# A change to a kernel

A Trainium2 kernel in raw Bass. Each change is traced through the code before it is run; then its result is given, and at the end why.

## The inputs

From the reference program:

~~~python
D_MODEL = 1024
BATCH = 1
SEQ = 512
DEPTH = 1
CHUNK = 64
QBLK = 128
N_HEADS_A = 4
HEAD_DIM_A = 64
V_DIM_A = 2 * HEAD_DIM_A
ATTN_WIDTH = N_HEADS_A * V_DIM_A
CONV_WIDTH = D_MODEL // 2
CONV_K = 31
N_REL_BUCKETS = 32
REL_MAX_DIST = 128
N_GROUPS = 8
EXPERTS_PER_GROUP = 8
N_EXPERTS = N_GROUPS * EXPERTS_PER_GROUP
TOP_K = 2
D_EXPERT = D_MODEL // 2
MOE_BLK = 128
EPS = 1e-6
Q_COLS = N_HEADS_A * 2 * HEAD_DIM_A
K_COLS = N_HEADS_A * 2 * HEAD_DIM_A
V_COLS = ATTN_WIDTH
GLU_COLS = 2 * CONV_WIDTH
GATE_COLS = 2 * D_MODEL
IN_COLS = Q_COLS + K_COLS + V_COLS + GLU_COLS + GATE_COLS
kernel_name = "hybrid_diffattn_conformer_hmoe_block"
_drawn_inputs = setup_inputs
def setup_inputs(seed: int = 0) -> dict:
    key = jax.random.key(seed)
    ks = jax.random.split(key, 26)
    def nrm(k, shape, scale):
        return jax.random.normal(k, shape, jnp.float32) * scale
    L, D = DEPTH, D_MODEL
    return {
        "x": nrm(ks[0], (BATCH, SEQ, D), 1.0),
        "w_in": nrm(ks[1], (L, D, IN_COLS), D ** -0.5),
        "lambda_q1": nrm(ks[2], (L, HEAD_DIM_A), 0.1),
        "lambda_k1": nrm(ks[3], (L, HEAD_DIM_A), 0.1),
        "lambda_q2": nrm(ks[4], (L, HEAD_DIM_A), 0.1),
        "lambda_k2": nrm(ks[5], (L, HEAD_DIM_A), 0.1),
        "g_subln": 1.0 + nrm(ks[6], (L, V_DIM_A), 0.02),
        "rel_bias": nrm(ks[7], (N_REL_BUCKETS, N_HEADS_A), 0.2),
        "w_attn_up": nrm(ks[8], (L, ATTN_WIDTH, D), ATTN_WIDTH ** -0.5),
        "w_dw": nrm(ks[9], (L, CONV_K, CONV_WIDTH), CONV_K ** -0.5),
        "b_dw": nrm(ks[10], (L, CONV_WIDTH), 0.02),
        "g_conv_ln": 1.0 + nrm(ks[11], (L, CONV_WIDTH), 0.02),
        "b_conv_ln": nrm(ks[12], (L, CONV_WIDTH), 0.02),
        "w_conv_pw2": nrm(ks[13], (L, CONV_WIDTH, D), CONV_WIDTH ** -0.5),
        "b_conv_pw2": nrm(ks[14], (L, D), 0.02),
        "w_out": nrm(ks[15], (L, D, D), D ** -0.5),
        "g_mix": 1.0 + nrm(ks[16], (L, D), 0.02),
        "g_ffn": 1.0 + nrm(ks[17], (L, D), 0.02),
        "w_router_group": nrm(ks[18], (L, D, N_GROUPS), D ** -0.5),
        "b_router_group": nrm(ks[19], (L, N_GROUPS), 0.01),
        "w_router_expert": nrm(ks[20], (L, D, N_EXPERTS), D ** -0.5),
        "b_router_expert": nrm(ks[21], (L, N_EXPERTS), 0.01),
        "w_exp_gate": nrm(ks[22], (L, N_EXPERTS, D, D_EXPERT), D ** -0.5),
        "w_exp_up": nrm(ks[23], (L, N_EXPERTS, D, D_EXPERT), D ** -0.5),
        "w_exp_down": nrm(ks[24], (L, N_EXPERTS, D_EXPERT, D), D_EXPERT ** -0.5),
        "g_final": 1.0 + nrm(ks[25], (D,), 0.02),
    }
def setup_inputs(seed=0):
    import zlib
    import numpy as np
    out = dict(_drawn_inputs(seed))
    spreads = {}
    factors = {'g_subln': 10.534,
     'g_conv_ln': 13.082,
     'b_conv_ln': 13.62,
     'b_conv_pw2': 10.194,
     'b_router_group': 25.118,
     'b_router_expert': 30.363,
     'g_final': 7.924,
     'lambda_k2': 2.728,
     'g_ffn': 5.582}
    for name, (base, spread) in spreads.items():
        noise = np.random.default_rng([zlib.crc32(name.encode()), seed]).standard_normal(out[name].shape)
        drawn = base * np.exp(spread * noise) if base else spread * noise
        out[name] = __import__('jax').numpy.asarray(drawn.astype(out[name].dtype))
    for name, factor in factors.items():
        out[name] = (out[name] * factor).astype(out[name].dtype)
    return out
~~~

## The kernel

This version passes the check below. Parts that the changes do not touch are left out, as marked.

~~~python
import math
from contextlib import ExitStack
import numpy as np
import concourse.bass as bass
from concourse import mybir
F32 = mybir.dt.float32
I32 = mybir.dt.int32
U32 = mybir.dt.uint32
F32R = mybir.dt.float32r
ALU = mybir.AluOpType
ACT = mybir.ActivationFunctionType
X = mybir.AxisListType.X
P = 128
SEQ, D = 512, 1024
T = SEQ // P
KD = D // P
CHUNK = 64
HEADS, HD, VD = 4, 64, 128
CW = 512
KC = CW // P
# ... lines 21 to 24 left out
NE = GROUPS * EPG
DE = 512
BLK = 32
NG = P // BLK
NBUF = 3
LEAD = NBUF
STATIC = 4096.0
MAXPOS = 162
ROUNDS = MAXPOS // NBUF
HEAVY = 21
SPACED = 8
QCOLS = D // NG
# ... lines 37 to 47 left out
VEC, NVEC = {}, 0
# ... lines 49 to 60 left out
def places():
# ... lines 62 to 158 left out
def conv_groups():
    done, groups = [0] * KC, []
# ... lines 161 to 173 left out
def block_kernel(nc, a, out):
# ... lines 175 to 177 left out
    with ExitStack() as ctx:
# ... lines 179 to 184 left out
        def ps(name, shape):
            return ctx.enter_context(nc.psum_tensor("ps_" + name, shape, F32))
        def sem(name):
            return ctx.enter_context(nc.semaphore(name))
# ... lines 189 to 223 left out
        def const(name, rows=P):
            at, w = CONST[name]
            return consts[0:rows, at:at + w]
        ident = const("ident")
# ... lines 228 to 241 left out
        xn = dense[:, 0:T * D].rearrange("p (t d) -> p t d", t=T)
# ... lines 243 to 255 left out
        def out_high(half, c, n=1):
            at = ((2048, 6144), (0, 4096))[half][c // 4] + c % 4 * NW
            return work_r[:, at:at + n * NW].rearrange("p (c n) -> p c n", n=NW)
        def out_weights(half):
            return w_o1 if half else ring[:, PLACE["o0"], :, :]
        def out_low(half):
            return w_o1_low if half else ring_r[:, PLACE["o0"], :, :]
        h2 = h2_sb[:, :, :].rearrange("p c s -> p (c s)").rearrange("p (t d) -> p t d", t=T)
# ... lines 264 to 268 left out
        onehot2 = working(2 * T * BLK).rearrange("p (t k s) -> p t k s", t=T, k=2)
        onehots = [working(T * BLK).rearrange("p (t s) -> p t s", t=T) for _ in range(NBUF)]
        rows_sb = working(QCOLS)
        hTb = working(QCOLS)
        gsig, act, actT = working(P), working(P), working(P)
        y_sb = [working(QCOLS) for _ in range(NBUF)]
        w_rows = [router_w[:, 0:SEQ], g_ffn[:, 0:SEQ], g_ffn[:, SEQ:2 * SEQ]]
        g_fin = weights[:, 0, 0:2, :].rearrange("p a n -> p (a n)")
        BUCKET = CONST["bucket"][0]
        NTABLE = MAXPOS + 3 * NE + 2
# ... lines 279 to 283 left out
        def h2T(t):
            return scratch[:, t * D:(t + 1) * D].rearrange("p (c s) -> p c s", s=P)
# ... lines 286 to 291 left out
        def late_temp(*shape, rows=P):
            return split_view(working(math.prod(shape))[0:rows], shape)
        NR = GROUPS + NE
        logits = split_view(g_ffn[:, 0:T * NR], (T, NR))
        sel = late_temp(T, GROUPS, EPG)
        hot_e = [split_view(onehot2.rearrange("p t k s -> p (t k s)"), (T, NE)), split_view(w_rows[2][:, 0:T * NE], (T, NE))]
        hot_sum = split_view(y_sb[1], (T, NE))
        hot_c = split_view(w_rows[2][:, T * NE:2 * T * NE], (T, NE))
# ... lines 300 to 306 stand in the diff
        ln_rstd = ps_oT
        conv_sum = [ps_s[:, 0, :], ps_s[:, 1, :], ps_t[:, :], ps_o[:, :]]
        ps_gu, ps_actT = bank[0], bank[0][:, 2 * P:]
        ps_rows, ps_hTb = bank[1], bank[1][:, QCOLS:]
        ps_y, ps_second = ps_s[:, 0, :], ps_s[:, 1, :]
# ... lines 312 to 319 stand in the diff
            return x[:, :, n * P:(n + 1) * P]
        in_const, in_const2, in_small, in_bcast = sem("in_const"), sem("in_const2"), sem("in_small"), sem("in_bcast")
        in_x = [sem(f"in_x{t}") for t in range(T)]
        in_ring = [sem(f"in_ring{i}") for i in range(NRING)]
# ... lines 324 to 330 left out
        x_sq_s, table_set = sem("x_sq_s"), sem("table_set")
# ... lines 332 to 361 left out
        w_ready, loop_w = sem("w_ready"), sem("loop_w")
        sums_begun, sums_done, sums_added = sem("sums_begun"), sem("sums_done"), sem("sums_added")
        in_w = [sem(f"in_w{i}") for i in range(3)]
        gu_done, down_done = sem("gu_done"), sem("down_done")
        hot_b, rows_done, rows_ready = sem("hot_b"), sem("rows_done"), sem("rows_ready")
        hTb_done, hTb_ready = sem("hTb_done"), sem("hTb_ready")
        gsig_ready, act_ready = sem("gsig_ready"), sem("act_ready")
        actT_done, actT_ready = sem("actT_done"), sem("actT_ready")
        y_ready = sem("y_ready")
        listed, place_free = sem("listed"), sem("place_free")
        loop_v = sem("loop_v")
        in_gfin = sem("in_gfin")
        z_ready, z_sq, z_rms, fin_ready, out_done = sem("z_ready"), sem("z_sq"), sem("z_rms"), sem("fin_ready"), sem("out_done")
        col = [0]
        def cols(n):
            col[0] += n
            assert col[0] <= 512
            return small[:, col[0] - n:col[0]]
        ssq, rms, rstd = cols(T), cols(T), cols(T)
# ... lines 381 to 384 left out
        ssq3, rms3, rstd3 = cols(T), cols(T), cols(T)
        wts = cols(2 * T)
        dest = cols(2 * T)
        def small_temp(*shape, rows=P):
            return split_view(cols(math.prod(shape))[0:rows], shape)
# ... lines 390 to 392 left out
        ekey, rank_e, eblk, expert_r, blocks, used = (small_temp(1, rows=NE) for _ in range(6))
        unused, first_pos, turn_lo, turn_hi, rounds, own_turns = (small_temp(1, rows=NE) for _ in range(6))
        load_no, load_next, free_after = (small_temp(1, rows=NE) for _ in range(3))
        own_hot, ecmp = small_temp(NBUF, rows=NE), small_temp(SEQ // BLK, rows=NE)
        first_of, rank_of, steps_of, pos_of, slot_of = (small_temp(2 * T) for _ in range(5))
        steps = hot_c.rearrange("p t e -> p (t e)")[:, 0:2 * T * (SEQ // BLK)].rearrange("p (j n) -> p j n", j=2 * T)
# ... lines 399 to 405 stand in the diff
        chunk_src = {
            "glu_b": w_in[:, :, OG + CW:OG + 2 * CW], "glu_a": w_in[:, :, OG:OG + CW],
            "q": w_in[:, :, OQ:OQ + NW], "k": w_in[:, :, OK:OK + NW], "v": w_in[:, :, OV:OV + NW],
# ... lines 409 to 414 left out
        def static_expert(n):
            return slice(NE - 1 - n, NE - n)
# ... lines 417 to 433 left out
        def bank_of(kind, m):
            return bank[AT[kind, m] % NBANK]
# ... lines 436 to 438 left out
        def _(sp):
# ... lines 440 to 442 left out
            for name, rows in VEC_ROWS:
                src = {"g_mix": "g_mix", "b_pw2": "b_conv_pw2", "b_dw": "b_dw", "g_ln": "g_conv_ln",
                       "b_ln": "b_conv_ln", "g_sub": "g_subln"}[name]
                sp.dma_start(rows29[at:at + rows, :], ap(src)[0].rearrange("(r p) -> r p", p=P)).then_inc(in_small, 16)
                at += rows
            sp.dma_start(taps_row, ap("w_dw")[0]).then_inc(in_small, 16)
            sp.dma_start(rb_sb[:, :], ap("rel_bias")).then_inc(in_small, 16)
            for n, name in enumerate(CHUNKS):
# ... lines 451 to 460 left out
                if name == "glu_b":
                    sp.dma_start(consts[:, P:], ap("consts")[:, P:]).then_inc(in_const2, 16)
                    for j, lam in enumerate(("lambda_q1", "lambda_k1", "lambda_q2", "lambda_k2")):
# ... lines 464 to 475 left out
            def load_third(base, i, e):
                at = slice(base + 2 * i, base + 2 * i + 2) if isinstance(base, int) else bass.ds(base + 2 * i, 2)
# ... lines 478 to 484 left out
            def load_first(n, i):
                if n:
                    sp.wait_ge(in_w[i], 16 * n)
                load_third(6 * n, i, slice(expert_of(n), expert_of(n) + 1))
            sp.wait_ge(scores_done, STEPS)
            sp.dma_start(w_o1, w_out[:, :, NW:D]).then_inc(in_o1, 16)
# ... lines 491 to 506 left out
            def load_values(n):
                e = sp.value_load(expert_at[0:1, bass.ds(n, 1)], min_val=0, max_val=NE - 1)
                base = sp.value_load(base_at[0:1, bass.ds(n, 1)], min_val=0, max_val=6 * (NBUF - 1))
                free = sp.value_load(free_at[0:1, bass.ds(n, 1)], min_val=1, max_val=MAXPOS)
                return bass.ds(e, 1), base, free
            def load_gate_up(n, e, base, free):
                sp.wait_ge(in_w[0], 16 * n)
                sp.wait_ge(gu_done, free)
                sp.sem_inc(place_free, 1)
# ... lines 516 to 520 left out
                sp.wait_ge(in_w[2], 16 * n)
                load_third(base, 2, e)
            n_loads = sp.value_load(loads_i, min_val=NBUF + 1, max_val=NE)
            with sp.Fori(NBUF, n_loads) as n:
# ... lines 525 to 535 stand in the diff
        def _(pool):
            pool.memset(pad[:, :, 0:TAPS - 1], 0.0).then_inc(pad_zero, 1)
            def split(n):
                name, j = PIECES[n]
# ... lines 540 to 549 left out
            for n in range(len(PIECES)):
# ... lines 551 to 554 left out
                if n == 3:
                    pool.wait_ge(bias_out, 16)
                    for h in range(HEADS):
                        row = bias_dram[h, 0:SEQ]
                        pool.dma_start(strip[:, h, :],
                                       bass.AP(tensor=row.tensor, offset=row.offset, ap=[[1, P], [1, SEQ]]))\
# ... lines 561 to 564 left out
            def wide_part(name, j, high, n, low):
                pool.wait_ge(high, n)
                at = slice(j * P, (j + 1) * P)
                pool.tensor_tensor(wide_low[name][:, :, at], chunk(name)[:, :, at], wide_high[name][:, :, at].bitcast(F32),
                                   ALU.subtract).then_inc(low, 1)
            def out_part(q):
                half, c = q // 4, q % 4 * 2
                pool.wait_ge(out_w_high, q + 1)
                pool.tensor_tensor(out_low(half)[:, c:c + 2, :], out_weights(half)[:, c:c + 2, :],
                                   out_high(half, c, 2).bitcast(F32), ALU.subtract).then_inc(out_w_low, 1)
# ... lines 575 to 590 left out
        def _(act_e):
            n_link = [0]
            def link(ins):
                n_link[0] += 1
                ins.then_inc(link_s, 1)
                act_e.wait_ge(link_s, n_link[0])
            act_e.dma_start(consts[:, 0:P], ap("consts")[:, 0:P]).then_inc(in_const, 16)
            act_e.wait_ge(eps_set, 1)
            act_e.activation(rms[:, 0:1], eps_col, ACT.Sqrt, bias=eps_col).then_inc(table_set, 1)
            act_e.wait_ge(table_set, 1)
            for t in range(T):
                if t % 2 == 0:
                    act_e.wait_ge(in_x[t + 1], 16)
                    act_e.activation(xn[:, t + 1, :], x[:, t + 1, :], ACT.Square, scale=D ** -0.5,
# ... lines 605 to 608 left out
                act_e.activation(rms[:, t:t + 1], ssq[:, t:t + 1], ACT.Sqrt, bias=eps_col).then_inc(x_rms, 1)
            def copy_bias():
                act_e.wait_ge(rb_done, 1)
                act_e.activation(scratch[0:HEADS, 0:512], ps_s[0:HEADS, 0, :], ACT.Copy).then_inc(rb_ready, 1)
                act_e.activation(scratch[0:HEADS, 512:640], ps_s[0:HEADS, 1, 0:P], ACT.Copy).then_inc(rb_ready, 1)
# ... lines 614 to 620 left out
            for c in range(KD):
                tile_ready(act_e, "xT", c)
                act_e.activation(hT[:, c, :], bank_of("xT", c)[:, :], ACT.Copy,
                                 scale=vec[:, VEC["g_mix"] + c:VEC["g_mix"] + c + 1]).then_inc(hT_high, 1)
# ... lines 625 to 654 left out
            def exps(s):
                act_e.wait_ge(max_ready, s + 1)
                n = P * (s % T + 1)
                for m in range(2):
                    j = 2 * (s % 2) + m
                    dst = ps_s[:, 1, 0:n] if m else e_sb[:, s % 2, 0:n]
                    act_e.activation(dst, ps_s[:, m, 0:n], ACT.Exp,
                                     bias=nmax[:, j:j + 1], accum_out=esum[:, 2 * s + m:2 * s + m + 1])\
# ... lines 663 to 669 left out
            def keep_o(s):
# ... lines 671 to 674 left out
                act_e.activation(osq_junk[:, s % 2, :], ps_o[:, 0:P], ACT.Square,
                                 scale=VD ** -0.5, accum_out=osq[:, s:s + 1]).then_inc(o_sq, 1)
            def silu(c):
                act_e.wait_ge(ln_ready, c + 1)
                act_e.activation(conv[:, c, :], conv[:, c, :], ACT.Silu,
                                 scale=vec[:, VEC["g_ln"] + c:VEC["g_ln"] + c + 1],
                                 bias=vec[:, VEC["b_ln"] + c:VEC["b_ln"] + c + 1]).then_inc(u_ready, 1)
            for s in range(STEPS + 1):
# ... lines 683 to 694 left out
                if s == 7:
                    for c in range(KC):
# ... lines 697 to 699 left out
                        act_e.activation(sq2[:, c % 2, :], conv[:, c, :], ACT.Square, scale=CW ** -0.5)\
                            .then_inc(sq_ready, 1)
                if s == 9:
                    tile_ready(act_e, "var", 0)
                    act_e.activation(ln, bank_of("var", 0)[:, :], ACT.Sqrt, bias=eps_col)\
# ... lines 705 to 708 left out
            act_e.activation(orms, osq, ACT.Sqrt, bias=eps_col).then_inc(o_rms, 1)
# ... lines 710 to 713 left out
            def wide_high_part(name, j, high):
                chunk_ready(act_e, name)
                at = slice(j * P, (j + 1) * P)
                act_e.activation(wide_high[name][:, :, at], chunk(name)[:, :, at], ACT.Copy).then_inc(high, 1)
            def out_high_part(q):
                half, c = q // 4, q % 4 * 2
                if half:
# ... lines 721 to 726 left out
                act_e.activation(out_high(half, c, 2), out_weights(half)[:, c:c + 2, :], ACT.Copy).then_inc(out_w_high, 1)
# ... lines 728 to 737 left out
            for h in range(HEADS):
                tile_ready(act_e, "oT", h)
                act_e.activation(oT_hi[:, h, :], bank_of("oT", h)[:, :], ACT.Copy, scale=gsub).then_inc(oT_high, 1)
# ... lines 741 to 761 left out
            for t in range(T):
                tile_out(act_e, "out", 2 * t)
                tile_out(act_e, "out", 2 * t + 1)
                act_e.activation(h2[:, t, :], x[:, t, :], ACT.Square, scale=D ** -0.5,
                                 accum_out=ssq2[:, t:t + 1]).then_inc(x2_sq, 1)
                act_e.wait_ge(x2_sq, t + 1)
                act_e.activation(rms2[:, t:t + 1], ssq2[:, t:t + 1], ACT.Sqrt, bias=eps_col).then_inc(x2_rms, 1)
# ... lines 769 to 777 left out
            act_e.activation(d_e, d_e, ACT.Exp).then_inc(e_exp, 1)
            def copy_rows(p):
                act_e.wait_ge(rows_done, p + 1)
                act_e.activation(rows_sb, ps_rows[:, 0:QCOLS], ACT.Copy).then_inc(rows_ready, 1)
# ... lines 782 to 794 stand in the diff
            rows_to_block(0)
            position(0, 0)
            position(1, 1)
            for done, banks, rows in ((d_done, ps_d, d_list), (w_done, ps_w, w_list)):
                for k in range(2):
                    act_e.wait_ge(done, k + 1)
# ... lines 801 to 816 stand in the diff
            def link(ins):
                n_link[0] += 1
                ins.then_inc(link_v, 1)
                dve.wait_ge(link_v, n_link[0])
            dve.memset(small[:, 511:512], EPS).then_inc(eps_set, 1)
            def square_x(t):
                dve.wait_ge(in_x[t], 16)
                dve.tensor_tensor_reduce(out=xn[:, t, :], in0=x[:, t, :], in1=x[:, t, :], scale=1.0 / D, scalar=0.0,
# ... lines 825 to 846 left out
            for j in range(2):
                dve.tensor_tensor_reduce(out=lam_in[:, 2 * j, :], in0=lam_in[:, 2 * j, :], in1=lam_in[:, 2 * j + 1, :],
                                         scale=1.0, scalar=0.0, op0=ALU.mult, op1=ALU.add,
# ... lines 850 to 883 left out
            def add_bias(s):
# ... lines 885 to 887 left out
                link(dve.tensor_tensor(
                    ps_s[:, :, 0:n], ps_s[:, :, 0:n],
                    strip[:, h, SEQ - n:SEQ].unsqueeze(1).to_broadcast([P, 2, n]), ALU.add))
                dve.tensor_reduce(nmax[:, 2 * (s % 2):2 * (s % 2) + 2], ps_s[:, :, 0:n], X, ALU.max, negate=True)\
                    .then_inc(max_ready, 1)
            def combine(s):
# ... lines 894 to 901 left out
                dve.scalar_tensor_tensor(out=a_sb[:, b, 0:n], in0=ps_s[:, 1, 0:n], scalar=eratio[:, b:b + 1],
# ... lines 903 to 972 left out
            for t in range(T):
                dve.wait_ge(in_x[t], 32)
                for half in range(2):
                    tile_ready(dve, "out", 2 * t + half)
                    xs = x[:, t, half * NW:(half + 1) * NW]
                    dve.tensor_tensor(xs, xs, bank_of("out", 2 * t + half)[:, :], ALU.add)\
                        .then_inc(copied("out", 2 * t + half), 1)
# ... lines 980 to 983 left out
                dve.scalar_tensor_tensor(out=h2[:, t, :].rearrange("p (c q) -> p c q", c=KD),
# ... lines 985 to 990 left out
            lg = ps_s[:, 0, 0:T * NR].rearrange("p (t n) -> p t n", n=NR)
# ... lines 992 to 1011 left out
            for k, hot in enumerate((hot_1, hot_2)):
# ... lines 1013 to 1015 left out
            pos8 = const("pos").unsqueeze(1).to_broadcast([P, 2 * T, BLK])
            pos4 = const("pos").unsqueeze(1).to_broadcast([P, T, BLK])
            ranks = ps_ranks[:, 0:T * NE].rearrange("p (t e) -> p t e", t=T)
            numbers, ones_e = const("block", NE), const("ones", NE)
            def static_places():
                at = slice(NE - NBUF, NE)
                link(dve.scalar_tensor_tensor(out=static_at, in0=hot_sum[:, :, at], scalar=STATIC, in1=ranks[:, :, at],
                                              op0=ALU.mult, op1=ALU.add))
            def static_onehot(p):
                pos = const("pos_static").unsqueeze(1).to_broadcast([P, T, BLK])
                dve.tensor_tensor(onehots[p], over(static_at[:, :, NBUF - 1 - p], BLK), pos,
                                  ALU.is_equal).then_inc(hot_b, 1)
            def rank_experts():
# ... lines 1029 to 1034 left out
                link(dve.tensor_scalar(ecmp, numbers[:, 0:SEQ // BLK], float(BLK), ps_t[0:NE, 0:1], ALU.mult, ALU.is_lt))
                dve.tensor_reduce(eblk, ecmp, X, ALU.add).then_inc(ranks_in, 1)
            def count_turns():
                dve.wait_ge(ranked, 1)
                link(dve.tensor_tensor(blocks, ps_tables[0:NE, 16:17], const("blocks_min", NE), ALU.max))
                link(dve.tensor_scalar(used, blocks, 1.0, None, ALU.min))
                link(dve.tensor_scalar(perm_t, ps_tables[0:NE, 128:128 + NE], const("opposite", NE), None, ALU.is_equal))
                link(dve.tensor_copy(expert_r, ps_tables[0:NE, 17:18]))
                dve.tensor_scalar(nblk_b, ones_e[:, 0:NE], blocks, None, ALU.mult).then_inc(nblk_ready, 1)
            def place_turns():
                link(dve.tensor_scalar(unused, used, -UNUSED, UNUSED, ALU.mult, ALU.add))
                dve.wait_ge(turns_done, 1)
                link(dve.tensor_reduce(rounds, ps_tables[0:NE, 0:NBUF], X, ALU.max))
                link(dve.tensor_tensor(own_hot, ps_tables[0:NE, 0:NBUF], const("class_of", NE), ALU.mult))
                link(dve.tensor_reduce(own_turns, own_hot, X, ALU.add))
                link(dve.tensor_scalar(own_turns, own_turns, -1.0, rounds, ALU.mult, ALU.add))
                link(dve.tensor_scalar(turn_lo, own_turns, const("movable", NE), ps_tables[0:NE, 8:9], ALU.mult, ALU.add))
# ... lines 1052 to 1055 left out
            def list_loads():
# ... lines 1057 to 1061 left out
                link(dve.tensor_scalar(order_cmp, ps_tables[0:NE, 192:192 + NE], first_pos, None, ALU.is_lt))
                link(dve.tensor_reduce(load_no, order_cmp, X, ALU.add))
                link(dve.tensor_scalar(load_next, load_no, 1.0, None, ALU.add))
                dve.tensor_scalar(load_hot, numbers[:, 0:NE], load_no, used, ALU.is_equal, ALU.mult).then_inc(tables_in, 1)
# ... lines 1066 to 1071 stand in the diff
                for k in range(2):
                    link(dve.tensor_tensor(hot_c, hot_e[k], ranks, ALU.mult))
                    link(dve.tensor_reduce(rank_of.rearrange("p (t k) -> p t k", k=2)[:, :, k], hot_c, X, ALU.add))
                    link(dve.tensor_tensor(hot_c, hot_e[k],
                                           ps_tables[:, 64:64 + NE].unsqueeze(1).to_broadcast([P, T, NE]), ALU.mult))
                    link(dve.tensor_reduce(first_of.rearrange("p (t k) -> p t k", k=2)[:, :, k], hot_c, X, ALU.add))
                link(dve.tensor_scalar(slot_of, rank_of, 1.0 / BLK, None, ALU.mult))
                link(dve.tensor_tensor(steps, over(slot_of, SEQ // BLK),
                                       const("block")[:, 0:SEQ // BLK].unsqueeze(1).to_broadcast([P, 2 * T, SEQ // BLK]),
# ... lines 1081 to 1085 left out
                link(dve.scalar_tensor_tensor(out=slot_of, in0=steps_of, scalar=-float(BLK), in1=rank_of,
                                              op0=ALU.mult, op1=ALU.add))
                link(dve.scalar_tensor_tensor(out=dest, in0=pos_of, scalar=float(BLK), in1=slot_of,
                                              op0=ALU.mult, op1=ALU.add))
                dve.tensor_scalar(dest, dest, -float(BLK * LEAD), None, ALU.add).then_inc(loop_v, 1)
# ... lines 1091 to 1098 left out
                link(dve.tensor_tensor(w_tk[:, :, 1], w_tk[:, :, 0], d_e, ALU.mult))
            def spread(rows, values, made):
                for k in range(2):
                    one = values.rearrange("p (t k) -> p t k", k=2)[:, :, k]
# ... lines 1103 to 1113 stand in the diff
                dve.wait_ge(loop_w, 3 * p + 1)
                dve.wait_ge(w_ready, p + 1)
                dve.scalar_tensor_tensor(out=w_rows[c], in0=d_list[:, 0, :], scalar=slot_at, in1=w_list[:, 0, :],
                                         op0=ALU.is_equal, op1=ALU.mult).then_inc(loop_w, 1)
                dve.scalar_tensor_tensor(out=ps_second, in0=d_list[:, 1, :], scalar=slot_at, in1=w_list[:, 1, :],
                                         op0=ALU.is_equal, op1=ALU.mult).then_inc(loop_w, 1)
                dve.wait_ge(loop_w, 3 * p + 3)
                dve.tensor_tensor(w_rows[c], w_rows[c], ps_second, ALU.add).then_inc(w_ready, 1)
                dve.tensor_scalar(slot_at, slot_at, float(BLK), None, ALU.add).then_inc(loop_w, 1)
            def add_half(number, half, banks):
                dve.wait_ge(sums_done, number)
                for g in range(NG):
                    rows = add_rows(2 * g + half)
                    ins = dve.tensor_tensor(rows, rows, banks[g].rearrange("p (t s) -> p t s", t=T), ALU.add)
                ins.then_inc(sums_added, 1)
            def gate_and_up(p):
                dve.wait_ge(gsig_ready, p + 1)
                dve.tensor_tensor(act, gsig, ps_gu[:, P:2 * P], ALU.mult).then_inc(act_ready, 1)
# ... lines 1132 to 1139 left out
            gate_and_up(0)
            list_loads()
            take_loads()
            place_rows()
            gate_and_up(1)
# ... lines 1145 to 1155 stand in the diff
            for p in range(LEAD):
# ... lines 1157 to 1183 stand in the diff
            def open_tile(kind, m):
                n = AT[kind, m]
                if n >= NBANK:
                    pe.wait_ge(bank_out[n % NBANK], n // NBANK)
                return bank[n % NBANK]
            def split_columns(kind, m, n):
# ... lines 1190 to 1197 left out
                for i, (w, rows) in enumerate(passes):
                    if n == 0 and i == 1:
                        pe.wait_ge(w_split, 1)
                    for c in range(KD):
# ... lines 1202 to 1205 left out
                        last = mm(dst[:, :], w[:, c, :], rows[:, c, :],
# ... lines 1207 to 1211 left out
            pe.transpose(dst[:, 0:NVEC], rows29, ident[0:NVEC, 0:NVEC])
            for c in range(KC):
                last = pe.transpose(dst[:, P + 32 * c:P + 32 * c + TAPS], taps_row[:, c * P:(c + 1) * P],
                                    ident[0:TAPS, 0:TAPS])
            last.then_inc(tile_done, 1)
            def bias_rows():
                pe.wait_ge(in_const2, 16)
                at, w = CONST["bucket"]
                mm(ps_s[0:HEADS, 0, :], rb_sb[:, :], consts[0:BUCKETS, at:at + SEQ], start=True, stop=True)
                mm(ps_s[0:HEADS, 1, 0:P], rb_sb[:, :], consts[0:BUCKETS, at + SEQ:at + w], start=True, stop=True)\
                    .then_inc(rb_done, 1)
            first = [open_tile("xT", c) for c in range(2)]
            for t in range(T):
                pe.wait_ge(xn_ready, t + 1)
                for c in range(2):
                    last = pe.transpose(first[c][:, t * P:(t + 1) * P], xn[:, t, c * P:(c + 1) * P], ident)
                    if t == T - 1:
                        last.then_inc(tile_done, 1)
            for c in range(2, KD):
                dst = open_tile("xT", c)
                for t in range(T):
                    last = pe.transpose(dst[:, t * P:(t + 1) * P], xn[:, t, c * P:(c + 1) * P], ident)
# ... lines 1234 to 1236 left out
            for n, (name, m) in enumerate(GLU):
                split_columns(name, m, n)
            pe.wait_ge(in_strip, 16 * HEADS)
            for h in range(HEADS):
                dst = open_tile("strip", h)
                mm(dst[:, :], const("flip"), strip[:, h, :], start=True, stop=True).then_inc(tile_done, 1)
# ... lines 1243 to 1246 left out
            for t in range(T):
                dst = open_tile("v", t)
                for i, (rows, w) in enumerate([(hT, w_high["v"]), (hT, w_low["v"]), (hT_low, w_high["v"])]):
                    for c in range(KD):
                        last = mm(dst[:, :], rows[:, c, t * P:(t + 1) * P], w[:, c, :],
                                  start=i + c == 0, stop=i == 2 and c == KD - 1)
                last.then_inc(tile_done, 1)
            def scores(s):
# ... lines 1255 to 1262 left out
                for m in range(2):
                    last = mm(ps_s[:, m, 0:n], qT[m * HD:(m + 1) * HD, h, i * P:(i + 1) * P],
                              kT[m * HD:(m + 1) * HD, h, 0:n], start=True, stop=True)
                last.then_inc(scores_done, 1)
            def transpose_a(s):
# ... lines 1268 to 1270 left out
                for j in range(s % T + 1):
                    last = pe.transpose(ps_t[:, j * P:(j + 1) * P], a_sb[:, s % 2, j * P:(j + 1) * P], ident)
# ... lines 1273 to 1354 left out
            def out_tile(t, half):
                dst = open_tile("out", 2 * t + half)
                rows = slice(t * P, (t + 1) * P)
                pe.wait_ge(out_w_high, 4 * half + 4)
# ... lines 1359 to 1362 left out
                pe.wait_ge(out_w_low, 4 * half + 4)
# ... lines 1364 to 1403 left out
            def gather(p, c):
                pe.wait_ge(hot_b, p + 1)
                for t in range(T):
                    for g in range(NG):
                        last = mm(ps_rows[g * BLK:(g + 1) * BLK, 0:QCOLS], onehots[c][:, t, :],
                                  h2[:, t, g * QCOLS:(g + 1) * QCOLS], start=t == 0, stop=t == T - 1)
                last.then_inc(rows_done, 1)
            def transpose_rows(p):
                pe.wait_ge(rows_ready, p + 1)
                for c in range(2):
                    last = pe.transpose(ps_hTb[:, c * P:(c + 1) * P], rows_sb[:, c * P:(c + 1) * P], ident)
                last.then_inc(hTb_done, 1)
            def gate_up(p, c, loads):
                pe.wait_ge(hTb_ready, p + 1)
                pe.wait_ge(in_w[0], 16 * loads)
                pe.wait_ge(in_w[1], 16 * loads)
                for r in range(KD):
                    rows = hTb[:, r % 2 * P + r // 2 * BLK:r % 2 * P + (r // 2 + 1) * BLK]
                    at = 6 * c + r // 4
                    for g in range(NG):
                        cols = slice(g // 2 * 256 + g % 2, g // 2 * 256 + 256, 2)
                        last = mm(ps_gu[g * BLK:(g + 1) * BLK, 0:2 * P].rearrange("p (a n) -> p a n", a=2),
                                  rows, weights[:, at:at + 3:2, r % 4, cols], start=r == 0, stop=r == KD - 1)
                last.then_inc(gu_done, 1)
            def transpose_act(p):
                pe.wait_ge(act_ready, p + 1)
                pe.transpose(ps_actT[:, 0:P], act, ident).then_inc(actT_done, 1)
            def down(p, c, loads):
                pe.wait_ge(actT_ready, p + 1)
                pe.wait_ge(in_w[2], 16 * loads)
                for k in range(NG):
                    for g in range(NG):
                        last = mm(ps_y[g * BLK:(g + 1) * BLK, 0:QCOLS], actT[:, k * BLK:(k + 1) * BLK],
                                  weights[:, 6 * c + 4 + k // 2, k % 2 * 2 + g // 2, g % 2 * QCOLS:(g % 2 + 1) * QCOLS],
                                  start=k == 0, stop=k == NG - 1)
                last.then_inc(down_done, 1)
            def rank_rows():
                pe.wait_ge(ranks_in, 1)
                mm(ps_tables[0:NE, 16:17], perm, eblk, start=True, stop=True)
                mm(ps_tables[0:NE, 17:18], perm, const("expert", NE), start=True, stop=True)
                mm(ps_tables[0:NE, 128:128 + NE], ones[0:NE, 0:NE], cmp, start=True, stop=True).then_inc(ranked, 1)
            def turns_of_classes():
                pe.wait_ge(nblk_ready, 1)
                mm(ps_tables[0:NE, 0:NBUF], nblk_b, const("class_of", NE), start=True, stop=True)
                mm(ps_tables[0:NE, 8:9], const("class_before", NE), blocks, start=True, stop=True).then_inc(turns_done, 1)
            def first_rows():
                pe.wait_ge(first_ready, 1)
                mm(ps_tables[:, 64:64 + NE], first_b, perm_t, start=True, stop=True)
                mm(ps_tables[0:NE, 192:192 + NE], first_b[:, 0:NE], ident[0:NE, 0:NE], start=True, stop=True)\
                    .then_inc(first_done, 1)
            def load_rows():
                pe.wait_ge(tables_in, 1)
                for n, column in enumerate((expert_r, const("base", NE), free_after)):
                    mm(ps_tables[0:1, 256 + n * NE:256 + (n + 1) * NE], column, load_hot, start=True, stop=True)
                mm(ps_tables[0:1, 256 + 3 * NE:257 + 3 * NE], rounds, ident[0:NE, 0:1], start=True, stop=True)
                mm(ps_tables[0:1, 257 + 3 * NE:258 + 3 * NE], used, ones[0:NE, 0:1], start=True, stop=True)
                mm(ps_loads[0:1, 0:MAXPOS], load_next, own, start=True, stop=True).then_inc(tables_done, 1)
            def spread_rows():
                for spread, done, banks, rows in ((d_spread, d_done, ps_d, d_list), (w_spread, w_done, ps_w, w_list)):
                    for k in range(2):
                        pe.wait_ge(spread, k + 1)
                        mm(banks[:, k, :], ones, rows[:, k, :], start=True, stop=True).then_inc(done, 1)
            def sum_experts(half, banks):
                for j in range(NBUF):
                    for g in range(NG):
                        rows = slice(g * BLK, (g + 1) * BLK)
                        last = mm(banks[g], y_sb[j][rows, half * P:(half + 1) * P], w_rows[j][rows, :],
                                  start=j == 0, stop=j == NBUF - 1)
                last.then_inc(sums_done, 1)
            def sum_round(n, half, banks):
                if half == 0:
                    pe.wait_ge(y_ready, NBUF * n)
                    pe.wait_ge(w_ready, NBUF * n + 1)
                pe.wait_ge(sums_added, 2 * n + half)
                pe.sem_inc(sums_begun, 1)
                sum_experts(half, banks)
            def lead(p):
                gate_up(p, p, p + 1)
                if p == 0:
                    turns_of_classes()
                gather(p + 1, (p + 1) % NBUF)
# ... lines 1485 to 1490 left out
                down(p, p, p + 1)
                if p == 1:
                    spread_rows()
            gather(0, 0)
            rank_rows()
            transpose_rows(0)
            for p in range(LEAD):
                lead(p)
# ... lines 1499 to 1525 stand in the diff
def kernel(**inputs):
    import concourse.bacc as bacc
    from concourse.bass_utils import run_bass_kernel_spmd
# ... lines 1529 to 1536 left out
    out = nc.dram_tensor("out_0", (1, SEQ, D), F32, kind="ExternalOutput").ap()
# ... lines 1538 to 1540 left out
~~~

## The check

Each version is built for the chip and then run in the instruction-level simulator with its race detector on. The run must end, and the outputs must be finite and agree with the reference within bounds. A version can fail by a data race, a semaphore race, a deadlock, NaN or inf, wrong values, a read of memory that it has not written, or a refusal by the build. The simulator fills memory that was never written with NaN and refuses most reads of bytes that still belong to an earlier tile. The race detector takes semaphore waits and drains, with what follows from them, as order. Queue order serves between TensorE's matmuls and transposes, except in the row-tile case below; on another engine it does not order a compute instruction's write after an earlier compute instruction's read, whatever the distance. It also counts as data races, when nothing orders them, two engines on one PSUM bank and 32-partition quadrant, reads included; two matmuls from different row tiles of one tiling mode into one bank and quadrant; and two Pool instructions in which different Q7 cores both read or both write the same 16 partitions, the cores being counted from each operand's start partition. A wait on an engine's compute instruction covers its earlier compute instructions. Most reads of SBUF or PSUM bytes last written under another tensor's name are refused, padding included.

## Change 1, to the kernel above

~~~diff
--- before.py
+++ after.py
@@ -300,7 +300,8 @@
         own, first_b = late_temp(MAXPOS, rows=NE), late_temp(P, rows=NE)
         row_key, cmp, perm, perm_t = (late_temp(NE, rows=NE) for _ in range(4))
         order_cmp, load_hot, nblk_b = (late_temp(NE, rows=NE) for _ in range(3))
-        pair_a, ps_s, pair_b, pair_c = (ps(name, [P, 2, 512]) for name in ("pair_a", "scores", "pair_b", "pair_c"))
+        ps_all = ps("all", [P, 8, 512])
+        pair_a, ps_s, pair_b, pair_c = (ps_all[:, 2 * n:2 * n + 2, :] for n in range(4))
         bank = [pair_a[:, 0, :], pair_a[:, 1, :], pair_b[:, 0, :]]
         ps_t, ps_o, ps_oT = pair_b[:, 1, :], pair_c[:, 0, :], pair_c[:, 1, :]
         e1_inverse = ps_s[:, 0, 0:1]
@@ -312,8 +313,13 @@
         ps_d, ps_w = pair_b, pair_c
         ps_tables, ps_ranks, ps_loads = ps_oT, ps_o, ps_t[:, 2 * P:]
         ps_add = [bank[2], ps_t, ps_o, ps_oT]
-        ps_last = [bank[0], bank[1], ps_y, ps_second]
-        pairs = [pair_a, ps_s, pair_b, pair_c]
+        LAST = (2, 3, 0, 1)
+        def columns_of(t, g):
+            return ps_all[:, t // 2 * 4 + g, t % 2 * QCOLS:(t % 2 + 1) * QCOLS]
+        def rows_of(t):
+            return ps_all[:, t // 2 * 4:t // 2 * 4 + 4, t % 2 * QCOLS:(t % 2 + 1) * QCOLS]
+        def by_group(rows):
+            return rows.rearrange("p (g n) -> p g n", g=NG)
         def xT_bank(n):
             return (pair_a, pair_b)[n // 2 % 2][:, n % 2, :]
         def add_rows(n):
@@ -399,7 +405,7 @@
         tables = consts[0:1, BUCKET:BUCKET + NTABLE].bitcast(I32)
         loads_at = tables[:, 0:MAXPOS]
         expert_at, base_at, free_at = (tables[:, MAXPOS + n * NE:MAXPOS + (n + 1) * NE] for n in range(3))
-        rounds_i, loads_i = (tables[:, MAXPOS + 3 * NE + n:MAXPOS + 3 * NE + n + 1] for n in range(2))
+        last_round, loads_i = (tables[:, MAXPOS + 3 * NE + n:MAXPOS + 3 * NE + n + 1] for n in range(2))
         eps_col = small[:, 511:512]
         w_in = ap("w_in")[0].rearrange("(c p) n -> p c n", p=P)
         OQ, OK, OV, OG = 0, 512, 1024, 1536
@@ -525,11 +531,11 @@
                 values = load_values(n)
                 load_gate_up(n, *values)
                 load_down(n, *values)
-            n_rounds = sp.value_load(rounds_i, min_val=3, max_val=ROUNDS)
-            sp.wait_ge(gu_done, NBUF * n_rounds)
+            last = sp.value_load(last_round, min_val=2, max_val=ROUNDS - 1)
+            sp.wait_ge(gu_done, NBUF * last + 1)
             sp.dma_start(g_fin, ap("g_final").partition_broadcast(P)).then_inc(in_gfin, 16)
-            for t in range(T):
-                sp.wait_ge(fin_ready, t + 1)
+            for n, t in enumerate(LAST):
+                sp.wait_ge(fin_ready, n + 1)
                 sp.dma_start(out[0, t * P:(t + 1) * P, :], x[:, t, :]).then_inc(out_done, 16)
             sp.wait_ge(out_done, 16 * T)
         @block.gpsimd
@@ -782,13 +788,17 @@
             def rows_to_block(p):
                 act_e.wait_ge(hTb_done, p + 1)
                 act_e.activation(hTb, ps_hTb[:, 0:QCOLS], ACT.Copy).then_inc(hTb_ready, 1)
-            def position(p, c):
+            def position(p, c, more=True):
                 act_e.wait_ge(gu_done, p + 1)
                 act_e.activation(gsig, ps_gu[:, 0:P], ACT.Silu).then_inc(gsig_ready, 1)
-                copy_rows(p + 1)
+                if more:
+                    copy_rows(p + 1)
                 act_e.wait_ge(actT_done, p + 1)
                 act_e.activation(actT, ps_actT[:, 0:P], ACT.Copy).then_inc(actT_ready, 1)
-                rows_to_block(p + 1)
+                if more:
+                    rows_to_block(p + 1)
+                else:
+                    act_e.activation(rms3[:, 0:1], eps_col, ACT.Sqrt, bias=eps_col).then_inc(table_set, 1)
                 act_e.wait_ge(down_done, p + 1)
                 act_e.activation(y_sb[c], ps_y[:, 0:QCOLS], ACT.Copy).then_inc(y_ready, 1)
             copy_rows(0)
@@ -801,16 +811,21 @@
                     act_e.activation(rows[:, k, :], banks[:, k, :], ACT.Copy).then_inc(list_ready, 1)
             position(2, 2)
             act_e.wait_ge(listed, 1)
-            n_rounds = act_e.value_load(rounds_i, min_val=3, max_val=ROUNDS)
-            with act_e.Fori(1, n_rounds) as r:
+            last = act_e.value_load(last_round, min_val=2, max_val=ROUNDS - 1)
+            with act_e.Fori(1, last) as r:
                 for c in range(NBUF):
                     position(NBUF * r + c, c)
-            for t in range(T):
-                act_e.wait_ge(z_ready, t + 1)
-                act_e.activation(h2[:, t, :], pairs[t][:, :, :].rearrange("p a n -> p (a n)"), ACT.Square, scale=D ** -0.5,
+            for c in range(NBUF):
+                position(NBUF * last + c, c, more=c < NBUF - 1)
+            def root(t):
+                act_e.activation(rms3[:, t:t + 1], ssq3[:, t:t + 1], ACT.Sqrt, bias=eps_col).then_inc(z_rms, 1)
+            act_e.wait_ge(table_set, 2)
+            for n, t in enumerate(LAST):
+                act_e.wait_ge(z_ready, n + 1)
+                act_e.activation(by_group(h2[:, t, :]), rows_of(t), ACT.Square, scale=D ** -0.5,
                                  accum_out=ssq3[:, t:t + 1]).then_inc(z_sq, 1)
-                act_e.wait_ge(z_sq, t + 1)
-                act_e.activation(rms3[:, t:t + 1], ssq3[:, t:t + 1], ACT.Sqrt, bias=eps_col).then_inc(z_rms, 1)
+                act_e.wait_ge(z_sq, n + 1)
+                root(t)
         @block.vector
         def _(dve):
             n_link = [0]
@@ -1066,6 +1081,7 @@
             def take_loads():
                 dve.wait_ge(tables_done, 1)
                 link(dve.tensor_copy(tables[:, MAXPOS:MAXPOS + 3 * NE + 2], ps_tables[0:1, 256:256 + 3 * NE + 2]))
+                link(dve.tensor_scalar(last_round, ps_tables[0:1, 256 + 3 * NE:257 + 3 * NE], -1.0, None, ALU.add))
                 link(dve.tensor_scalar(loads_at, ps_loads[0:1, 0:MAXPOS], 1.0, None, ALU.max))
                 dve.engine_nop().then_inc(listed, 1)
             def place_rows():
@@ -1103,11 +1119,11 @@
                     dve.tensor_tensor(rows[:, k, :].rearrange("p (t s) -> p t s", t=T), over(one, P),
                                       ident.unsqueeze(1).to_broadcast([P, T, P]), ALU.mult).then_inc(made, 1)
             hot_k = onehot2.rearrange("p t k s -> p (t k) s")
-            def next_onehot(c, n):
-                dve.wait_ge(loop_v, 2 * n + 1)
-                dve.wait_ge(hot_b, n + LEAD)
+            def next_onehot(c, p):
+                dve.wait_ge(loop_v, 2 * p + 1)
+                dve.wait_ge(hot_b, p + LEAD - 1)
                 dve.tensor_tensor(hot_k, over(dest, BLK), pos8, ALU.is_equal).then_inc(loop_v, 1)
-                dve.wait_ge(loop_v, 2 * n + 2)
+                dve.wait_ge(loop_v, 2 * p + 2)
                 dve.tensor_tensor(onehots[c], onehot2[:, :, 0, :], onehot2[:, :, 1, :], ALU.add).then_inc(hot_b, 1)
                 dve.tensor_scalar(dest, dest, -float(BLK), None, ALU.add).then_inc(loop_v, 1)
             def weigh_slots(p, c):
@@ -1145,11 +1161,12 @@
             dve.wait_ge(loop_v, 1)
             spread(d_list, dest, d_spread)
             dve.wait_ge(d_spread, 2)
-            next_onehot(0, 0)
+            dve.sem_inc(loop_v, 2)
+            next_onehot(0, 1)
             weigh_choices()
             spread(w_list, wts, w_spread)
             gate_and_up(2)
-            next_onehot(1, 1)
+            next_onehot(1, 2)
             dve.wait_ge(list_ready, 4)
             dve.sem_inc(loop_w, 1)
             dve.sem_inc(w_ready, 1)
@@ -1157,27 +1174,34 @@
                 weigh_slots(p, p)
             dve.wait_ge(xT_ready, 2 * T)
             dve.sem_inc(sums_added, 2)
-            n_rounds = dve.value_load(rounds_i, min_val=3, max_val=ROUNDS)
-            with dve.Fori(1, n_rounds) as r:
+            def add_sums(r):
+                add_half(2 * r, 0, ps_add)
+                add_half(2 * r + 1, 1, ps_add)
+            last = dve.value_load(last_round, min_val=2, max_val=ROUNDS - 1)
+            with dve.Fori(1, last) as r:
                 for c in range(NBUF):
                     p = NBUF * r + c
                     gate_and_up(p)
-                    next_onehot((c + 2) % NBUF, p - 1)
+                    next_onehot((c + 2) % NBUF, p)
                     if c == 0:
-                        add_half(2 * r, 0, ps_add)
-                        add_half(2 * r + 1, 1, ps_add)
+                        add_sums(r)
                     weigh_slots(p, c)
-            add_half(2 * n_rounds, 0, ps_add)
-            add_half(2 * n_rounds + 1, 1, ps_last)
-            def final_norm(t):
-                dve.wait_ge(z_rms, t + 1)
+            gate_and_up(NBUF * last)
+            next_onehot(2, NBUF * last)
+            add_sums(last)
+            weigh_slots(NBUF * last, 0)
+            gate_and_up(NBUF * last + 1)
+            weigh_slots(NBUF * last + 1, 1)
+            weigh_slots(NBUF * last + 2, 2)
+            gate_and_up(NBUF * last + 2)
+            def final_norm(n, t):
+                dve.wait_ge(z_rms, n + 1)
                 link(dve.reciprocal(rstd3[:, t:t + 1], rms3[:, t:t + 1]))
-                dve.scalar_tensor_tensor(out=x[:, t, :], in0=pairs[t][:, :, :].rearrange("p a n -> p (a n)"),
-                                         scalar=rstd3[:, t:t + 1], in1=g_fin,
+                dve.scalar_tensor_tensor(out=by_group(x[:, t, :]), in0=rows_of(t), scalar=rstd3[:, t:t + 1], in1=by_group(g_fin),
                                          op0=ALU.mult, op1=ALU.mult).then_inc(fin_ready, 1)
             dve.wait_ge(in_gfin, 16)
-            for t in range(T):
-                final_norm(t)
+            for n, t in enumerate(LAST):
+                final_norm(n, t)
         @block.tensor
         def _(pe):
             mm = pe.matmul
@@ -1499,27 +1523,60 @@
             pe.wait_ge(listed, 1)
             pe.wait_ge(list_ready, 4)
             pe.sem_inc(sums_done, 1)
-            n_rounds = pe.value_load(rounds_i, min_val=3, max_val=ROUNDS)
-            with pe.Fori(1, n_rounds) as r:
+            def position(r, c, more=True):
+                p = NBUF * r + c
+                loads = pe.value_load(loads_at[0:1, bass.ds(p, 1)], min_val=1, max_val=NE)
+                gate_up(p, c, loads)
+                if c == 0:
+                    sum_round(r, 0, ps_add)
+                if more:
+                    gather(p + 1, (c + 1) % NBUF)
+                transpose_act(p)
+                if more:
+                    transpose_rows(p + 1)
+                if c == 0:
+                    sum_round(r, 1, ps_add)
+                down(p, c, loads)
+            last = pe.value_load(last_round, min_val=2, max_val=ROUNDS - 1)
+            with pe.Fori(1, last) as r:
                 for c in range(NBUF):
-                    p = NBUF * r + c
-                    loads = pe.value_load(loads_at[0:1, bass.ds(p, 1)], min_val=1, max_val=NE)
-                    gate_up(p, c, loads)
-                    if c == 0:
-                        sum_round(r, 0, ps_add)
-                    gather(p + 1, (c + 1) % NBUF)
-                    transpose_act(p)
-                    transpose_rows(p + 1)
-                    if c == 0:
-                        sum_round(r, 1, ps_add)
-                    down(p, c, loads)
-            sum_round(n_rounds, 0, ps_add)
-            sum_experts(1, ps_last)
-            for t in range(T):
-                pe.wait_ge(sums_added, 2 * n_rounds + 2)
-                for c in range(KD):
-                    last = pe.transpose(pairs[t][:, c // 4, c % 4 * P:(c % 4 + 1) * P], x[:, t, c * P:(c + 1) * P], ident)
-                last.then_inc(z_ready, 1)
+                    position(r, c)
+            def turn_back(t, g):
+                for c in range(2 * g, 2 * g + 2):
+                    mm(columns_of(t, g)[:, c % 2 * P:(c % 2 + 1) * P], x[:, t, c * P:(c + 1) * P], ident,
+                       start=t % 2 + c % 2 == 0, stop=False)
+            def add_rows_of(c, t, groups):
+                for g in groups:
+                    rows = slice(g * BLK, (g + 1) * BLK)
+                    done = mm(columns_of(t, g), w_rows[c][rows, t * P:(t + 1) * P], y_sb[c][rows, :],
+                              start=False, stop=c == NBUF - 1 and t % 2 == 1)
+                return done
+            ALL, FREE, USED = range(NG), (1, 3), (0, 2)
+            position(last, 0)
+            position(last, 1)
+            pe.wait_ge(sums_added, 2 * last + 2)
+            pe.wait_ge(hTb_ready, NBUF * last + 3)
+            pe.wait_ge(w_ready, NBUF * last + 4)
+            pe.wait_ge(y_ready, NBUF * last + 2)
+            pe.sem_inc(sums_begun, 1)
+            for t, groups in ((2, ALL), (3, ALL), (0, FREE), (1, FREE)):
+                for g in groups:
+                    turn_back(t, g)
+            for c in range(2):
+                for t, groups in ((2, ALL), (3, ALL), (0, FREE), (1, FREE)):
+                    add_rows_of(c, t, groups)
+            position(last, 2, more=False)
+            turn_back(0, 0)
+            pe.wait_ge(y_ready, NBUF * last + 3)
+            pe.sem_inc(sums_begun, 1)
+            for t in (2, 3):
+                add_rows_of(2, t, ALL).then_inc(z_ready, 1)
+            for t in (0, 1):
+                for g in USED if t else (2,):
+                    turn_back(t, g)
+                for c in range(2):
+                    add_rows_of(c, t, USED)
+                add_rows_of(2, t, ALL).then_inc(z_ready, 1)
 _INS = ["x", "w_in", "lambda_q1", "lambda_k1", "lambda_q2", "lambda_k2", "g_subln", "rel_bias", "w_attn_up", "w_dw",
         "b_dw", "g_conv_ln", "b_conv_ln", "w_conv_pw2", "b_conv_pw2", "w_out", "g_mix", "g_ffn", "w_router_group",
         "b_router_group", "w_router_expert", "b_router_expert", "w_exp_gate", "w_exp_up", "w_exp_down", "g_final"]
~~~

### Trace

1. Hunks in order.
- PSUM becomes one tensor `ps_all` [P,8,512]: `pair_a` banks 0-1, `ps_s` 2-3, `pair_b` 4-5, `pair_c` 6-7. `columns_of(t,g)` is bank `t//2*4+g`, columns `t%2*256` onward; `rows_of(t)` is four banks by 256 columns.
- `rounds_i` becomes `last_round`, set to rounds-1 in `take_loads`.
- Sync: `g_fin` load waits `gu_done >= NBUF*last+1`; stores follow `LAST`.
- Scalar: last round peeled; `more=False` adds a Sqrt into `rms3[:,0:1]`; squares read `rows_of(t)`.
- Vector: `next_onehot` renumbered with `sem_inc(loop_v,2)`; last round peeled; two final `add_half` gone; `final_norm` reads `rows_of(t)`.
- Tensor: last round peeled; `turn_back` and `add_rows_of` build the result in PSUM.

2. Bank map. `ps_gu`, `ps_actT` bank 0; `ps_rows`, `ps_hTb` bank 1; `ps_y` bank 2; `ps_second` bank 3; `ps_add` banks 4-7. Tiles 2,3 use banks 4-7; tiles 0,1 use banks 0-3. Write L for `last`; the last positions are 3L, 3L+1, 3L+2.

3. `last_round`. Old loop: rounds 1..n-1. New: 1..L-1 plus peeled L, with L=n-1. The same positions. The write follows a linked copy and precedes `listed`; it is an fp32 to int32 `tensor_scalar` like the `loads_at` line beside it. All loop engines load it after `listed` or on the writing engine through `link`; the sync engine's wait before its loads is left out.

4. `g_fin` overlays `weights[:,0,0:2,:]`, slot 0, read by `gate_up(p, c=0)` only (`at = 6*c + r//4`, slots at and at+2). The last such reader is p=3L, which brings `gu_done` to 3L+1. The wait matches exactly. `down` uses slots 4,5. This closes.

5. `loop_v`. `place_rows` gives 1, `sem_inc` gives 3. `next_onehot(0,1)` waits 3, raises to 4, waits 4, ends at 5; p=2 waits 5. In the loop p=3 waits 7, reached after p=2. `hot_b` wait p+2 equals old n+3 with n=p-1. The added `sem_inc` sits behind `wait_ge(loop_v,1)`, so the count is 1 when it fires. `next_onehot(c,p)` serves `gather(p+2)`: call p=1 takes `hot_b` to 4, which `gather(3)` needs. The final call p=3L gives 3L+3, needed by `gather(3L+2)`. Counts agree.

6. Deadlock search in the peeled round. `weigh_slots` opens with a left-out line; the new `pe.sem_inc(sums_begun,1)` calls suggest a wait on `sums_begun` there. `sum_round(L,0)`, `(L,1)` take it to 2L; the tail adds two. PE waits `w_ready >= 3L+4`: initial 1 plus one per position 0..3L+2 gives 3L+4, so DVE does `weigh_slots(3L+2)` before `gate_and_up(3L+2)`, as written. Its printed waits are DVE's own counts; its first wait is not printed. `hTb_ready` 3L+3 comes from `rows_to_block(3L+2)` inside Scalar's position 3L+1; `y_ready` 3L+2 ends that position. `sums_added`: 2 plus two per round gives 2L+2 after `add_sums(L)`. All reachable before PE's position 3L+2.

7. First `turn_back` group, banks 4-7, 1, 3. Banks 4-7 last read by `add_half`: closed by `sums_added >= 2L+2`, which also orders the read of `x`. Bank 1 last read by `rows_to_block(3L+2)`: `hTb_ready`. Bank 3 last read by the add in `weigh_slots(3L+2)`: `w_ready >= 3L+4`. No later engine touches banks 1 or 3 until the squares, as `more=False` drops gather and copies.

8. Written-bits. `start` is set only for t even, c even: once per bank, clearing the whole bank on all four quadrants, per the Trainium skill's PSUM page. The c-odd and t-odd matmuls find clear bits and overwrite; `add_rows_of` adds. Bank 0: `turn_back(0,0)` starts after `position(last,2)`; `turn_back(1,0)` writes columns 256-511 with clear bits, overwriting the old `actT` bytes. Bank 2: `turn_back(0,2)` starts, then tile 1. Every (t,g) gets c=0,1,2: FREE early, USED late, c=2 for ALL. Values look right: `x` holds transposed blocks (`add_rows`), and `columns_of(t,g)` covers columns g*256 onward.

9. `turn_back(0,0)` against bank 0 readers. `down(3L+2)` waited `actT_ready >= 3L+3`, Scalar's last read of bank 0, after its Silu. DVE's `gate_and_up` read is covered by `transpose_act`'s `act_ready`. Bank 2 is rewritten after `y_ready >= 3L+3`. Both close.

10. Row tiles. `add_rows_of` matmuls have K=32 at partitions 32g: row tile g into bank g (or 4+g), 128 output partitions. Within this mode each bank always gets the same row tile: bank 4+g from g, banks 0-3 from g. `turn_back` is K=128, M=128, another tiling mode; `down` and `gate_up` are K=128, M=32. Could a `turn_back` into bank 4 race the following K=32 matmul? The check counts row tiles of one tiling mode; these differ in mode, and the passing `sum_round` followed by `gather`/`down` mixes modes only on different banks. In tile 0's tail, `add_rows_of(2,0,ALL)` then `turn_back(1,0)` hit bank 0 across modes, row tile 0 start in both; bank 2 involves start row 64 against 0. By the check's wording queue order serves here; a residual risk.

11. Squares and final norm. `z_ready` increments: t=2, t=3, t=0, t=1. Scalar: `wait_ge(z_ready, 1)` then reads `rows_of(2)` = banks 4-7, columns 0-255, all 128 partitions. PE, right after the increment for t=2, issues `add_rows_of(2, 3, ALL)` into banks 4-7, columns 256-511, with no wait. Is anything ordering Scalar's read after those writes? Scalar waits only `z_ready >= 1`; PE waits for nothing from Scalar. Two engines on the same bank and quadrant, unordered; the PSUM page states disjoint columns of one bank still collide, and the check counts it. In the old code each tile had its own pair of banks.

12. The same again. DVE's `final_norm(0,2)` waits `z_rms >= 1` and reads banks 4-7; Scalar's square of tile 3 (after `z_ready >= 2`) reads banks 4-7 with no wait on `fin_ready`: read against read on one bank, counted. Tiles 0 and 1 repeat both on banks 0-3: the square of tile 0 at `z_ready >= 3` against `turn_back(1,0)`, `turn_back(1,2)` and the adds.

13. Remaining places. The dummy Sqrt into `rms3[:,0:1]` is ordered before `root(0)` by `wait_ge(table_set,2)`. Scalar writes `h2`, last read by `gather(3L+2)`, covered by `z_ready`. DVE writes `x[:,t]` after `z_rms`, which follows `z_ready` and the `turn_back` reads of that tile. Stores wait `fin_ready` in `LAST` order. The single PSUM tensor is 16 KiB per partition, exactly the eight banks. Operands are fp32, one PSUM input per DVE instruction, matmul outputs inside one bank.

14. Weighing. Counts close in steps 3-9 on the printed lines. The fault in step 11 lacks any ordering on every schedule: Scalar's read of banks 4-7 for tile 2 against TensorE's writes for tile 3 into the same banks, followed by the Scalar/Vector sharing of step 12. The unprinted wait in `weigh_slots` could hang earlier but nothing printed points to it. Forecast: a PSUM bank conflict reported as a data race.

Verdict before the run: it fails with a data race (chance of passing: 7 in 100).

### Result

The version failed with a data race.

~~~text
PsumBankConflict: PSUM bank conflict (core 0): Activation READ(ps_all) and the earlier PE WRITE(ps_all) both use PSUM bank 4, partitions 0-31, and nothing orders them: the earlier instruction is PE instruction #6974 and engine Activation is only synchronized with PE instructions through #6973.
Prior Instruction I-5113 :  PE Matmult out=[dt.float32@ps_all_set+2304:[[4096, 128], [1, 256]]] in=[dt.float32@sb_late_set+2048:[[3700, 32], [1, 256]], dt.float32@sb_g_ffn_set+896:[[1024, 32], [1, 128]]] start_tensor_calc=False stop_tensor_calc=True tile_size=(32, 128) tile_position=(0, 0) 
Current Instruction I-1066 : ACT Activation wait:S[z_ready]>=1 out=[dt.float32@sb_hT_set+2048:[[4096, 128], [1, 1024]], dt.float32@sb_small_set+134:[[512, 128], [1, 1]]] in=[dt.float32@ps_all_set+2048:[[4096, 128], [512, 4], [1, 256]], 0, 0.03125, 0] func=ActivationFunctionType.Square  update:S[z_sq]++1
~~~

## Trying a fix

Step 11 found it: Activation's Square of tile 2, waiting z_ready>=1, reads bank 4 columns 0-255 while PE #6974 writes tile 3 at column 256 (+2304). Step 12's cases need the same: no reader before both tiles of a bank set are written, no DVE before both squares.

~~~diff
--- before.py
+++ after.py
@@ -822,5 +822,5 @@
             act_e.wait_ge(table_set, 2)
             for n, t in enumerate(LAST):
-                act_e.wait_ge(z_ready, n + 1)
+                act_e.wait_ge(z_ready, n // 2 * 2 + 2)
                 act_e.activation(by_group(h2[:, t, :]), rows_of(t), ACT.Square, scale=D ** -0.5,
                                  accum_out=ssq3[:, t:t + 1]).then_inc(z_sq, 1)
@@ -1196,5 +1196,5 @@
             gate_and_up(NBUF * last + 2)
             def final_norm(n, t):
-                dve.wait_ge(z_rms, n + 1)
+                dve.wait_ge(z_rms, n // 2 * 2 + 2)
                 link(dve.reciprocal(rstd3[:, t:t + 1], rms3[:, t:t + 1]))
                 dve.scalar_tensor_tensor(out=by_group(x[:, t, :]), in0=rows_of(t), scalar=rstd3[:, t:t + 1], in1=by_group(g_fin),
~~~

Scalar now waits for 2, 2, 4, 4 on z_ready, so TensorE is done with four banks before they are read; the vector engine waits likewise on z_rms, so both squares are over. TensorE waits for neither, so no cycle arises. All reads also follow the stop matmul of their bank. The remaining risks are tile 1's mix of K=128 and K=32 matmuls in banks 0 and 2, and values, which the first run never reached. Chance of passing: 86 in 100.

The patched version passed the check.

The run confirms that the two new waits close the reported conflict and those of step 12, and that counts and values agree; the z_rms hunk was not tested alone, and the patched version was not run on a chip. The patch cures the fault. It gives up overlap: tile 2's square no longer runs beside tile 3's last adds, nor its norm beside tile 3's square; tiles 0 and 1 likewise. The check reports no further place.

## Why change 1 failed

The deciding rule is in the check and in the Trainium skill, "PSUM — Partial Sum Buffer": two engines on one bank and quadrant collide even at disjoint columns, reads included. On a chip an overlap raises a collision error and can corrupt the read (not run). Before the change the per-tile waits sufficed, because `pairs[t]` gave each tile two banks of its own.

The trace in hindsight. Step 11 decided it. One reading is false and did not touch the verdict: step 6 says that `weigh_slots` opens with a left-out line and an unprinted wait, and step 14 repeats it. Its `def` is line 1113, the last of its hunk, and the printed `dve.wait_ge(loop_w, 3 * p + 1)` follows directly, so all its waits are printed and are the Vector engine's own counts. Step 12's Scalar/Vector sharing and the repeat on banks 0-3 were never reported, since the run stopped at the first conflict; the patched version orders both. Step 3 rested on a left-out sync wait, step 8 on the partly printed `add_rows` layout; the pass of the patched version bears both out. Step 10's doubt on mixed tiling modes drew no report, and the patched version keeps that mix unchanged in the same banks; the chip's behaviour stays open.

To carry over. When a change packs several result tiles into one PSUM bank by columns, check that each read is ordered before or after every TensorE write to the same bank and 32-partition quadrant, not only against the writes to its own columns, and that ScalarE and VectorE never access that bank and quadrant unordered.
